# A change to a kernel

A Trainium2 kernel in Tile. Each change is traced through the code before it is run; then its result is given, and at the end why.

## The inputs

From the reference program:

~~~python
D_MODEL = 2048
BATCH = 1
SEQ = 256
DEPTH = 2
GRID_W = 64
POOL_WINDOWS = (2, 4, 8, 16)
POOL_GROUPS = 4
POOL_GROUP_W = D_MODEL // 16
POOL_W = POOL_GROUPS * POOL_GROUP_W
ATT_HEAD_DIM = 128
ATT_HEADS = (D_MODEL - POOL_W) // ATT_HEAD_DIM
ATT_KV_HEADS = 4
ATT_GROUP = ATT_HEADS // ATT_KV_HEADS
Q_W = ATT_HEADS * ATT_HEAD_DIM
KV_W = ATT_KV_HEADS * ATT_HEAD_DIM
Q_BLOCK = 128
ROPE_THETA = 10000.0
AB_IN_W = POOL_W + Q_W + 2 * KV_W
AB_OUT_W = POOL_W + Q_W
MLSTM_HEADS = 8
MLSTM_HEAD_DIM = D_MODEL // MLSTM_HEADS
MLSTM_W = MLSTM_HEADS * MLSTM_HEAD_DIM
MLSTM_CHUNK = 64
C_IN_W = 4 * MLSTM_W + 4 * MLSTM_HEADS
FORGET_BIAS = 3.0
D_FF = 5632
CONV_WIDTH = 3
NORM_EPS = 1e-6
kernel_name = "hybrid_pool_gqa_mlstm_convffn_encoder"
_drawn_inputs = setup_inputs
def setup_inputs(seed: int = 0) -> dict:
    key = jax.random.key(seed)
    ks = jax.random.split(key, 20)
    n_even = (DEPTH + 1) // 2
    n_odd = DEPTH // 2
    f32 = jnp.float32
    def dense(k, shape, fan_in):
        return jax.random.normal(k, shape, f32) * (fan_in ** -0.5)
    def gain(k, shape):
        return 1.0 + 0.02 * jax.random.normal(k, shape, f32)
    x = jax.random.normal(ks[0], (BATCH, SEQ, D_MODEL), f32)
    norm_mix = gain(ks[1], (DEPTH, D_MODEL))
    norm_ffn = gain(ks[2], (DEPTH, D_MODEL))
    w_in_ab = dense(ks[3], (n_even, D_MODEL, AB_IN_W), D_MODEL)
    pool_w = dense(ks[4], (n_even, POOL_GROUPS, POOL_GROUP_W, POOL_GROUP_W), POOL_GROUP_W)
    pool_scale = gain(ks[5], (n_even, POOL_W))
    q_norm = gain(ks[6], (n_even, ATT_HEAD_DIM))
    k_norm = gain(ks[7], (n_even, ATT_HEAD_DIM))
    w_out_ab = dense(ks[8], (n_even, AB_OUT_W, D_MODEL), AB_OUT_W)
    w_in_c = dense(ks[9], (n_odd, D_MODEL, C_IN_W), D_MODEL)
    gate_base = jnp.array([0.0, FORGET_BIAS, 0.0, FORGET_BIAS], f32)[None, :, None]
    b_gate_c = (gate_base + 0.1 * jax.random.normal(ks[10], (n_odd, 4, MLSTM_HEADS), f32)).reshape(
        n_odd, 4 * MLSTM_HEADS
    )
    h_norm_c = gain(ks[11], (n_odd, MLSTM_W))
    w_out_c = dense(ks[12], (n_odd, MLSTM_W, D_MODEL), MLSTM_W)
    w_up = dense(ks[13], (DEPTH, D_MODEL, 2 * D_FF), D_MODEL)
    conv_w = dense(ks[14], (DEPTH, CONV_WIDTH, 2 * D_FF), CONV_WIDTH)
    conv_b = 0.02 * jax.random.normal(ks[15], (DEPTH, 2 * D_FF), f32)
    w_down = dense(ks[16], (DEPTH, D_FF, D_MODEL), D_FF)
    return {
        "x": x,
        "norm_mix": norm_mix,
        "norm_ffn": norm_ffn,
        "w_in_ab": w_in_ab,
        "pool_w": pool_w,
        "pool_scale": pool_scale,
        "q_norm": q_norm,
        "k_norm": k_norm,
        "w_out_ab": w_out_ab,
        "w_in_c": w_in_c,
        "b_gate_c": b_gate_c,
        "h_norm_c": h_norm_c,
        "w_out_c": w_out_c,
        "w_up": w_up,
        "conv_w": conv_w,
        "conv_b": conv_b,
        "w_down": w_down,
    }
def setup_inputs(seed=0):
    import zlib
    import numpy as np
    out = dict(_drawn_inputs(seed))
    spreads = {}
    factors = {'pool_scale': 4.151,
     'q_norm': 8.0,
     'k_norm': 8.0,
     'h_norm_c': 23.05,
     'norm_ffn': 3.138,
     'conv_b': 3.208}
    for name, (base, spread) in spreads.items():
        noise = np.random.default_rng([zlib.crc32(name.encode()), seed]).standard_normal(out[name].shape)
        drawn = base * np.exp(spread * noise) if base else spread * noise
        out[name] = jnp.asarray(drawn.astype(out[name].dtype))
    for name, factor in factors.items():
        out[name] = (out[name] * factor).astype(out[name].dtype)
    return out
~~~

## The kernel

This version passes the check below. Parts that the changes do not touch are left out, as marked.

~~~python
from contextlib import ExitStack
import numpy as np
import concourse.bass as bass
import concourse.tile as tile
from concourse import mybir
from concourse._compat import with_exitstack
F32 = mybir.dt.float32
F32R = mybir.dt.float32r
AF = mybir.ActivationFunctionType
ALU = mybir.AluOpType
AX = mybir.AxisListType
PSUM = bass.MemoryType.PSUM
P = 128
D = 2048
S = 256
KT = D // P
GRID_W = 64
THETA = 10000.0
EPS = 1e-6
HD = 128
HEADS = 12
KVH = 4
GROUP = HEADS // KVH
WINDOWS = (2, 4, 8, 16)
MH = 8
MD = 256
DFF = 5632
FT = DFF // P
FCH = [8, 8, 8, 8, 8, 4]
CH = 8
NEG = -1.0e30
ATT_PARTS = [[4 + h for h in range(8)], [0, 1, 2, 3], [4 + h for h in range(8, 12)]]
ML_PARTS = [list(range(12)), list(range(12, 16))]
C_GAIN = 0
C_ID = 64
C_ONE = C_ID + P
C_CONV = C_ONE + P
C_PSC = C_CONV + 2 * 88 * 4
C_HN = C_PSC + 4
NC_ALL = C_HN + 16
A_QN = 0
A_COS = A_QN + 512
A_PW = A_COS + 512
A_INV = A_PW + 512
NC_ATT = A_INV + 1024
M_MSK = 0
M_BG = M_MSK + 512
NC_ML = M_BG + 32
class Stream:
    def __init__(self, nc, wpool, spool, srcs, load_ahead, split_ahead):
        self.nc, self.wpool, self.spool, self.srcs = nc, wpool, spool, srcs
        self.la, self.sa = load_ahead, split_ahead
        self.w, self.hl = {}, {}
        self.n_load = self.n_split = self.at = 0
    def _load(self):
        i = self.n_load
        w = self.wpool.tile([P, CH * P], F32, tag="w", name=f"w{i}")
        self.nc.sync.dma_start(w, self.srcs[i])
        self.w[i] = w
        self.n_load += 1
    def _split(self):
        i = self.n_split
        w = self.w.pop(i)
        hl = self.spool.tile([P, 2, CH * P], F32R, tag="hl", name=f"hl{i}")
        self.nc.scalar.copy(hl[:, 0, :], w)
        self.nc.vector.tensor_sub(hl[:, 1, :], w, hl[:, 0, :].bitcast(F32))
        self.hl[i] = hl
        self.n_split += 1
    def ahead(self, i):
        n = len(self.srcs)
        while self.n_load < min(n, i + self.la + 1):
            if self.n_load >= self.n_split + self.la - self.sa + 1:
                self._split()
            self._load()
        while self.n_split < min(n, i + self.sa + 1):
            self._split()
    def next(self):
        i = self.at
        self.ahead(i)
        self.at += 1
        return self.hl.pop(i)
@with_exitstack
def trunk(ctx: ExitStack, tc: tile.TileContext, xT, call, catt, cml, wgate, weights, out):
    nc = tc.nc
    v, a, g, pe = nc.vector, nc.scalar, nc.gpsimd, nc.tensor
    def pool(name, bufs, **kw):
        return ctx.enter_context(tc.tile_pool(name=name, bufs=bufs, **kw))
    cp = pool("const", 1)
    xp = pool("xres", 1)
    actp = pool("act", 1)
    wp = pool("wraw", 6)
    sp = pool("wsplit", 4)
    smp = pool("small", 2)
    mmp = pool("mm", 2, space=PSUM)
    psp = pool("ps", 4, space=PSUM)
    cst = cp.tile([P, NC_ALL], F32, tag="call", name="cst")
    a.dma_start(cst[:, :C_CONV], call[:, :C_CONV])
    x = xp.tile([P, KT, S], F32, tag="x", name="x")
    st = Stream(nc, wp, sp, weights, 5, 2)
    for i in range(4):
        nc.sync.dma_start(x[:, 4 * i : 4 * i + 4, :], xT[:, 4 * i : 4 * i + 4, :])
        st.n_load < 3 and st._load()
    a.dma_start(cst[:, C_CONV:], call[:, C_CONV:])
    ident = cst[:, C_ID : C_ID + P]
    ones = cst[:, C_ONE : C_ONE + P]
    def gain(n, k):
        c = C_GAIN + n * KT + k
        return cst[:, c : c + 1]
    def mm(out_, lhsT, rhs, start, stop):
        pe.matmul(out_, lhsT, rhs, start=start, stop=stop, skip_group_check=True)
    def rsqrt(ss, n, scale, name):
        t = smp.tile([P, n], F32, tag=f"rv{n}", name=f"rv_{name}")
        v.tensor_scalar(t, ss, scale, EPS, ALU.mult, ALU.add)
        y = smp.tile([P, n], F32, tag=f"ry{n}", name=f"ry_{name}")
        g.tensor_tensor(y, t, mhalf[:, :n], ALU.pow)
        e = smp.tile([P, n], F32, tag=f"re{n}", name=f"re_{name}")
        v.tensor_mul(e, y, y)
        v.tensor_mul(e, e, t)
        v.tensor_scalar(e, e, -0.5, 1.5, ALU.mult, ALU.add)
        v.tensor_mul(e, e, y)
        return e
    mhalf = cp.tile([P, 8], F32, tag="mhalf", name="mhalf")
    v.memset(mhalf, -0.5)
    class Norm:
        def __init__(self, n):
            self.n = n
            self.xx = actp.tile([P, KT, 2, S], F32R, tag="A", name=f"xx{n}")
            self.acc = smp.tile([P, S], F32, tag="acc", name=f"acc{n}")
            self.done = 0
        def add(self, k, cnt):
            n = self.n
            for j in range(k, k + cnt):
                a.activation(self.xx[:, j, 0, :], x[:, j, :], AF.Copy, scale=gain(n, j))
                v.scalar_tensor_tensor(
                    self.xx[:, j, 1, :], x[:, j, :], gain(n, j),
                    self.xx[:, j, 0, :].bitcast(F32), ALU.mult, ALU.subtract)
                if self.done == 0:
                    a.activation(self.acc, x[:, j, :], AF.Square)
                else:
                    sq = smp.tile([P, S], F32, tag="sq", name=f"sq{n}_{j}")
                    a.activation(sq, x[:, j, :], AF.Square)
                    g.tensor_add(self.acc, self.acc, sq)
                self.done += 1
        def finish(self):
            n = self.n
            pt = psp.tile([P, 512], F32, tag="ps", name=f"nps{n}")
            for t in range(2):
                mm(pt[:, t : t + 1], self.acc[:, t * P : t * P + P], ones[:, 0:1], True, True)
            self.rcol = rsqrt(pt[:, 0:2], 2, 1.0 / D, f"n{n}")
            dg = smp.tile([P, 2, P], F32, tag="sq", name=f"dg{n}")
            for t in range(2):
                v.tensor_scalar_mul(dg[:, t, :], ident, self.rcol[:, t : t + 1])
            pr = psp.tile([P, 512], F32, tag="ps", name=f"npr{n}")
            mm(pr[:, 0:S], ones, dg.rearrange("p a b -> p (a b)"), True, True)
            self.R = smp.tile([P, S], F32, tag="R", name=f"R{n}")
            v.tensor_copy(self.R, pr[:, 0:S])
    def stat_group(act, kts, name):
        ps = mmp.tile([P, 2, 2, S], F32, tag="mm", name=name)
        stat_part(ps, act, kts, True, True)
        return ps
    def stat_part(ps, act, kts, first, last):
        n = len(kts)
        hl = None
        for i, k in enumerate(kts):
            if i % 4 == 0:
                hl = st.next()
            src = act(k)
            for m in range(2):
                c = ((i % 4) * 2 + m) * P
                mm(ps[:, m].rearrange("p a b -> p (a b)"), hl[:, 0, c : c + P],
                   src.rearrange("p a b -> p (a b)"), first and i == 0, False)
                mm(ps[:, m, 1, :], hl[:, 1, c : c + P], src[:, 0, :], False, last and i == n - 1)
    def mov_group(act, name):
        ps = mmp.tile([P, 2, 512], F32, tag="mm", name=name)
        hl = None
        for k in range(KT):
            if k % 2 == 0:
                hl = st.next()
            src = act(k)
            c = (k % 2) * 512
            for t in range(2):
                xh, xl = src[:, 0, t * P : t * P + P], src[:, 1, t * P : t * P + P]
                mm(ps[:, t, :], xh, hl[:, 0, c : c + 512], k == 0, False)
                mm(ps[:, t, :], xh, hl[:, 1, c : c + 512], False, False)
                mm(ps[:, t, :], xl, hl[:, 0, c : c + 512], False, k == KT - 1)
        return ps
    def gather(tp, ps, name):
        tb = tp.tile([P, 2, S], F32, tag="tb", name=f"tb_{name}")
        a.copy(tb, ps[:, :, 1, :])
        v.tensor_add(tb, ps[:, :, 0, :], tb)
        return tb
    def bc(ap, n):
        return ap.unsqueeze(1).to_broadcast([ap.shape[0], n, ap.shape[1]])
    def out_proj(cat, norm, tp, name, parts):
        pss = [mmp.tile([P, 2, 2, S], F32, tag="mm", name=f"op{name}_{i}") for i in range(2)]
        for i, kts in enumerate(parts):
            for ps in pss:
                stat_part(ps, cat, kts, i == 0, i == len(parts) - 1)
        for d2 in range(KT // 2):
            ps = pss[d2] if d2 < 2 else stat_group(cat, sum(parts, []), f"op{name}_{d2}")
            u = gather(tp, ps, f"op{name}_{d2}")
            xs = x[:, 2 * d2 : 2 * d2 + 2, :]
            g.tensor_add(xs, xs, u)
            norm.add(2 * d2, 2)
    def attention_layer(norm, nxt):
        with ExitStack() as es:
            def lp(name, bufs):
                return es.enter_context(tc.tile_pool(name=name, bufs=bufs, reuse_waits="tile"))
            kp, tp, t1p = lp("att_c", 1), lp("att_t", 2), lp("att_1", 1)
            kc = tp.tile([P, A_PW], F32, tag="rot", name="katt")
            a.dma_start(kc, catt[:, :A_PW])
            catb = [actp.tile([P, 8, 2, S], F32R, tag=f"B{i}", name=f"cat{i}") for i in range(2)]
            def cat(k):
                return catb[k // 8][:, k % 8]
            tab = kp.tile([P, 4, 2, P], F32, tag="tab", name="tab")
            for i in range(4):
                gn = kc[:, A_QN + i * P : A_QN + (i + 1) * P]
                tr = kc[:, A_COS + (i % 2) * 2 * P : A_COS + (i % 2 + 1) * 2 * P]
                g.tensor_mul(tab[:, i], tr.rearrange("p (t d) -> p t d", t=2), bc(gn, 2))
            def block(ps, ti, dst, name):
                rot = tp.tile([P, 2, 512], F32, tag="rot", name=f"rot_{name}")
                for t in range(2):
                    q0 = tp.tile([P, 512], F32, tag="q0", name=f"q0_{name}{t}")
                    a.activation(q0, ps[:, t, :], AF.Copy, scale=norm.rcol[:, t : t + 1])
                    sq = t1p.tile([P, 512], F32, tag="qsq", name=f"qsq_{name}{t}")
                    g.tensor_mul(sq, q0, q0)
                    ss = smp.tile([P, 4], F32, tag="qss", name=f"qss_{name}{t}")
                    v.tensor_reduce(ss, sq.rearrange("p (h d) -> p h d", h=4), AX.X, ALU.add)
                    rq = rsqrt(ss, 4, 1.0 / HD, f"q{name}{t}")
                    t2 = t1p.tile([P, 512], F32, tag="qt2", name=f"qt2_{name}{t}")
                    q4 = q0.rearrange("p (h a b c) -> p h a b c", h=4, a=2, b=2)
                    o4 = t2.rearrange("p (h a b c) -> p h a b c", h=4, a=2, b=2)
                    gs = tab[:, ti + 1, t].rearrange("p (a b c) -> p a b c", a=2, b=2)
                    for b in range(2):
                        gb = gs[:, :, b, :].unsqueeze(1).to_broadcast([P, 4, 2, 32])
                        v.tensor_mul(o4[:, :, :, b, :], q4[:, :, :, 1 - b, :], gb)
                    r = rot[:, t, :]
                    g.tensor_mul(r.rearrange("p (h d) -> p h d", h=4),
                                 q0.rearrange("p (h d) -> p h d", h=4), bc(tab[:, ti, t], 4))
                    g.tensor_add(r, r, t2)
                    r4 = r.rearrange("p (h d) -> p h d", h=4)
                    v.tensor_mul(r4, r4, rq.unsqueeze(2).to_broadcast([P, 4, P]))
                for h2 in range(2):
                    tr = psp.tile([P, 2, S], F32, tag="ps", name=f"tr_{name}{h2}")
                    for h in range(2):
                        for t in range(2):
                            c = (2 * h2 + h) * P
                            pe.transpose(tr[:, h, t * P : t * P + P], rot[:, t, c : c + P], ident)
                    d = dst(h2)
                    a.copy(d[:, 0], tr)
                    v.tensor_sub(d[:, 1], tr, d[:, 0].bitcast(F32))
            def head(h, qt, hh, kt, vt):
                kv = h // GROUP
                sc = psp.tile([P, 2, S], F32, tag="ps", name=f"sc{h}")
                for t in range(2):
                    q_h = qt[:, 0, hh, t * P : t * P + P]
                    q_l = qt[:, 1, hh, t * P : t * P + P]
                    mm(sc[:, t, :], q_h, kt[:, 0, kv, :], t == 0, False)
                    mm(sc[:, t, :], q_h, kt[:, 1, kv, :], False, False)
                    mm(sc[:, t, :], q_l, kt[:, 0, kv, :], False, t == 1)
                scale = HD ** -0.5
                mx = smp.tile([P, 2], F32, tag="mx", name=f"mx{h}")
                v.tensor_reduce(mx, sc, AX.X, ALU.max)
                v.tensor_scalar_mul(mx, mx, -scale)
                pr = tp.tile([P, 2, S], F32, tag="pr", name=f"pr{h}")
                sm = smp.tile([P, 2], F32, tag="sm", name=f"sm{h}")
                for t in range(2):
                    a.activation(pr[:, t, :], sc[:, t, :], AF.Exp, bias=mx[:, t : t + 1], scale=scale,
                                 accum_out=sm[:, t : t + 1])
                v.reciprocal(sm, sm)
                for t in range(2):
                    v.tensor_scalar_mul(pr[:, t, :], pr[:, t, :], sm[:, t : t + 1])
                tr = psp.tile([P, 2, S], F32, tag="ps", name=f"ptr{h}")
                for s_ in range(2):
                    for t in range(2):
                        pe.transpose(tr[:, s_, t * P : t * P + P], pr[:, t, s_ * P : s_ * P + P], ident)
                pt = tp.tile([P, 2, 2, S], F32R, tag="pt", name=f"pt{h}")
                a.copy(pt[:, 0], tr)
                v.tensor_sub(pt[:, 1], tr, pt[:, 0].bitcast(F32))
                ov = psp.tile([P, 2, S], F32, tag="ps", name=f"ov{h}")
                for s_ in range(2):
                    v_h = vt[:, 0, s_, kv * P : kv * P + P]
                    v_l = vt[:, 1, s_, kv * P : kv * P + P]
                    mm(ov[:, 0, :], v_h, pt[:, 0, s_, :], s_ == 0, False)
                    mm(ov[:, 0, :], v_h, pt[:, 1, s_, :], False, False)
                    mm(ov[:, 0, :], v_l, pt[:, 0, s_, :], False, s_ == 1)
                c = cat(4 + h)
                a.copy(c[:, 0, :], ov[:, 0, :])
                v.tensor_sub(c[:, 1, :], ov[:, 0, :], c[:, 0, :].bitcast(F32))
            def xx(k):
                return norm.xx[:, k]
            ps = mov_group(xx, "kproj")
            norm.finish()
            kt = kp.tile([P, 2, 4, S], F32R, tag="kt", name="kt")
            block(ps, 2, lambda h2: kt[:, :, 2 * h2 : 2 * h2 + 2, :], "k")
            vt = kp.tile([P, 2, 2, 512], F32R, tag="vt", name="vt")
            for qb in range(3):
                ps = mov_group(xx, f"qproj{qb}")
                qt = [tp.tile([P, 2, 2, S], F32R, tag="qt", name=f"qt{qb}{i}") for i in range(2)]
                block(ps, 0, lambda h2: qt[h2], f"q{qb}")
                if qb == 0:
                    ps = mov_group(xx, "vproj")
                    vf = tp.tile([P, 2, 512], F32, tag="rot", name="vf")
                    for t in range(2):
                        a.activation(vf[:, t, :], ps[:, t, :], AF.Copy, scale=norm.rcol[:, t : t + 1])
                    a.copy(vt[:, 0], vf)
                    v.tensor_sub(vt[:, 1], vf, vt[:, 0].bitcast(F32))
                for hh in range(4):
                    head(qb * 4 + hh, qt[hh // 2], hh % 2, kt, vt)
            pw = tp.tile([P, 4, P], F32, tag="rot", name="pw")
            a.dma_start(pw.rearrange("p g d -> p (g d)"), catt[:, A_PW : A_PW + 512])
            inv = tp.tile([P, 4, S], F32, tag="rot", name="inv")
            a.dma_start(inv.rearrange("p g d -> p (g d)"), catt[:, A_INV:])
            for g2 in range(2):
                ps = stat_group(xx, list(range(KT)), f"pool{g2}")
                u = gather(tp, ps, f"pool{g2}")
                v.tensor_mul(u, u, bc(norm.R, 2))
                py = psp.tile([P, 2, S], F32, tag="ps", name=f"py{g2}")
                for j in range(2):
                    gi = 2 * g2 + j
                    w = WINDOWS[gi]
                    pad = tp.tile([P, S + 16], F32, tag="q0", name=f"pad{gi}")
                    v.memset(pad, 0.0)
                    v.tensor_copy(pad[:, 8 : 8 + S], u[:, j, :])
                    n, ln = 1, S + 16
                    cur = pad
                    while n < w:
                        nx = t1p.tile([P, S + 16], F32, tag=("qsq", "qt2")[n.bit_length() % 2], name=f"w{gi}_{n}")
                        ln -= n
                        v.tensor_add(nx[:, :ln], cur[:, :ln], cur[:, n : n + ln])
                        cur, n = nx, 2 * n
                    o = 8 - w // 2
                    ms = tp.tile([P, S], F32, tag="pr", name=f"ms{gi}")
                    v.tensor_mul(ms, cur[:, o : o + S], inv[:, gi])
                    v.tensor_sub(ms, ms, u[:, j, :])
                    mm(py[:, j, :], pw[:, gi, :], ms, True, True)
                    ys = tp.tile([P, S], F32, tag="pr", name=f"ys{gi}")
                    a.activation(ys, py[:, j, :], AF.Copy, scale=cst[:, C_PSC + gi : C_PSC + gi + 1])
                    c = cat(gi)
                    a.copy(c[:, 0, :], ys)
                    v.tensor_sub(c[:, 1, :], ys, c[:, 0, :].bitcast(F32))
            out_proj(cat, nxt, tp, "0", ATT_PARTS)
    def mlstm_layer(norm, nxt):
        with ExitStack() as es:
            def lp(name, bufs):
                return es.enter_context(tc.tile_pool(name=name, bufs=bufs, reuse_waits="tile"))
            kp, tp, t1p = lp("ml_c", 1), lp("ml_t", 2), lp("ml_1", 1)
            kc = kp.tile([P, NC_ML], F32, tag="kc", name="kml")
            a.dma_start(kc, cml)
            wgf = t1p.tile([P, KT, 32], F32, tag="vf", name="wgf")
            a.dma_start(wgf, wgate)
            wg = t1p.tile([P, KT, 2, 32], F32R, tag="at", name="wg")
            a.copy(wg[:, :, 0, :], wgf)
            v.tensor_sub(wg[:, :, 1, :], wgf, wg[:, :, 0, :].bitcast(F32))
            identr = kp.tile([P, P], F32R, tag="identr", name="identr")
            a.copy(identr, ident)
            catb = [actp.tile([P, 8, 2, S], F32R, tag=f"B{i}", name=f"mcat{i}") for i in range(2)]
            def cat(k):
                return catb[k // 8][:, k % 8]
            def xx(k):
                return norm.xx[:, k]
            def gates():
                ps = psp.tile([P, 2, 2, 32], F32, tag="ps", name="gps")
# ... lines 364 to 371 left out
                gb = kp.tile([P, 2, 32], F32, tag="gb", name="gb")
                a.copy(gb, ps[:, :, 1, :])
                v.tensor_add(gb, ps[:, :, 0, :], gb)
                gp = kp.tile([P, 2, 2, 40], F32, tag="gp", name="gp")
# ... lines 376 to 384 left out
                rows = psp.tile([P, 2, S], F32, tag="ps", name="rows")
# ... lines 386 to 390 left out
                Q = slice(0, 40)
                ra = t1p.tile([40, 4, S], F32, tag="vf", name="rows_a")
                rb = t1p.tile([40, 4, S], F32, tag="at", name="rows_b")
# ... lines 394 to 409 left out
                gr = kp.tile([40, 2, S], F32R, tag="gr", name="gr")
                a.copy(gr[:, 0], gg)
                v.tensor_sub(gr[:, 1], gg, gr[:, 0].bitcast(F32))
                cols = psp.tile([P, 2, 2, 40], F32, tag="ps", name="cols")
# ... lines 414 to 418 left out
                mc = kp.tile([P, 2, 8, 2, 2], F32, tag="mc", name="mc")
# ... lines 420 to 424 left out
            def scaled(ps, name, scale, hl):
                u = gather(tp, ps, name)
                v.scalar_tensor_tensor(u, u, scale, bc(norm.R, 2), ALU.mult, ALU.mult)
                if not hl:
                    return u
                r = tp.tile([P, 2, 2, S], F32R, tag=name[0] + "hl", name=f"hl_{name}")
                a.copy(r[:, 0], u)
                v.tensor_sub(r[:, 1], u, r[:, 0].bitcast(F32))
                return r
# ... lines 434 to 439 left out
            def scores(h, q, kk, gr, mc):
                G = psp.tile([P, 2, S], F32, tag="ps", name=f"G{h}")
# ... lines 442 to 446 left out
                arg = t1p.tile([P, 6 * P], F32, tag="arg", name=f"arg{h}")
# ... lines 448 to 451 left out
                qk = psp.tile([P, 2, S], F32, tag="ps", name=f"qk{h}")
# ... lines 453 to 458 left out
                den = smp.tile([P, 4], F32, tag="den", name=f"den{h}")
# ... lines 460 to 462 left out
                r = smp.tile([P, 4], F32, tag="denr", name=f"denr{h}")
# ... lines 464 to 466 left out
                A = t1p.tile([P, 2, S], F32, tag="Amat", name=f"A{h}")
# ... lines 468 to 472 left out
                tr = psp.tile([P, 2, S], F32, tag="ps", name=f"atr{h}")
# ... lines 474 to 476 left out
                at = t1p.tile([P, 2, 2, S], F32R, tag="at", name=f"at{h}")
# ... lines 478 to 480 left out
            def values(h, at, vt, hh):
                av = psp.tile([P, 2, MD], F32, tag="ps", name=f"av{h}")
# ... lines 483 to 489 left out
                ss = smp.tile([P, 2], F32, tag="hss", name=f"hss{h}")
                hn = t1p.tile([P, 2, MD], F32, tag="hn", name=f"hn{h}")
# ... lines 492 to 497 left out
            def gated(h, hn, og):
                tr = psp.tile([P, 2, S], F32, tag="ps", name=f"htr{h}")
                for e in range(2):
                    for t in range(2):
                        pe.transpose(tr[:, e, t * P : t * P + P], hn[:, t, e * P : e * P + P], ident)
                y = t1p.tile([P, 2, S], F32, tag="y", name=f"y{h}")
                for e in range(2):
                    c = C_HN + 2 * h + e
                    v.scalar_tensor_tensor(y[:, e, :], tr[:, e, :], cst[:, c : c + 1], og[:, e, :],
                                           ALU.mult, ALU.mult)
                dst = catb[h // 4][:, (2 * h) % 8 : (2 * h) % 8 + 2]
                a.copy(dst[:, :, 0, :], y)
                v.tensor_sub(dst[:, :, 1, :], y, dst[:, :, 0, :].bitcast(F32))
            gr = mc = None
            for hp in range(MH // 2):
                ps = mov_group(xx, f"mv{hp}")
                if hp == 0:
                    norm.finish()
                vf = t1p.tile([P, 2, 512], F32, tag="vf", name=f"mvf{hp}")
                for t in range(2):
                    a.activation(vf[:, t, :], ps[:, t, :], AF.Copy, scale=norm.rcol[:, t : t + 1])
                vt = t1p.tile([P, 2, 2, 512], F32R, tag="vt", name=f"mvt{hp}")
                a.copy(vt[:, 0], vf)
                v.tensor_sub(vt[:, 1], vf, vt[:, 0].bitcast(F32))
                if hp == 0:
                    gr, mc = gates()
                for hh in range(2):
                    h = 2 * hp + hh
                    q = scaled(stat_group(xx, list(range(KT)), f"mq{h}"), f"q{h}", MD ** -0.5, True)
                    kk = scaled(stat_group(xx, list(range(KT)), f"mk{h}"), f"k{h}", 1.0, True)
                    at = scores(h, q, kk, gr, mc)
                    hn = values(h, at, vt, hh)
                    o = scaled(stat_group(xx, list(range(KT)), f"mo{h}"), f"o{h}", 1.0, False)
                    og = t1p.tile([P, 2, S], F32, tag="og", name=f"og{h}")
                    a.activation(og, o, AF.Exp, scale=-1.0)
                    g.tensor_scalar_add(og, og, 1.0)
                    v.reciprocal(og, og)
                    gated(h, hn, og)
            out_proj(cat, nxt, tp, "1", ML_PARTS)
    def ffn_layer(layer, norm, nxt):
        with ExitStack() as es:
            def lp(name, bufs):
                return es.enter_context(tc.tile_pool(name=name, bufs=bufs, reuse_waits="tile"))
            tp = lp(f"ff{layer}", 2)
            def cw(tl, j):
                c = C_CONV + layer * 88 * 4 + tl * 4 + j
                return cst[:, c : c + 1]
            def xx(k):
                return norm.xx[:, k]
            def up(f, gt, i):
                ps = stat_group(xx, list(range(KT)), f"up{layer}_{f}")
                if f == 0:
                    norm.finish()
                u = gather(tp, ps, f"up{layer}_{f}")
                g.tensor_mul(u, u, bc(norm.R, 2))
                y = tp.tile([P, 2, S], F32, tag="y", name=f"y{layer}_{f}")
                for j in range(2):
                    tl = f + j * FT
                    a.activation(y[:, j, :], u[:, j, :], AF.Identity, scale=cw(tl, 1), bias=cw(tl, 3))
                    v.scalar_tensor_tensor(y[:, j, 1:S], u[:, j, 0 : S - 1], cw(tl, 0), y[:, j, 1:S],
                                           ALU.mult, ALU.add)
                    v.scalar_tensor_tensor(y[:, j, 0 : S - 1], u[:, j, 1:S], cw(tl, 2), y[:, j, 0 : S - 1],
                                           ALU.mult, ALU.add)
                s_ = tp.tile([P, S], F32, tag="silu", name=f"s{layer}_{f}")
                a.activation(s_, y[:, 0, :], AF.Silu)
                v.tensor_mul(s_, s_, y[:, 1, :])
                a.copy(gt[:, i, 0, :], s_)
                v.tensor_sub(gt[:, i, 1, :], s_, gt[:, i, 0, :].bitcast(F32))
            def down_evac(u, d0, last):
                xs = x[:, d0 : d0 + 2, :]
                if last and nxt is None:
                    v.tensor_add(xs, xs, u)
                    nc.sync.dma_start(out[:, d0 : d0 + 2, :], xs)
                    return
                g.tensor_add(xs, xs, u)
                if last:
                    nxt.add(d0, 2)
            def down(c, gt, last):
                for d2 in range(KT // 2):
                    ps = stat_group(lambda k: gt[:, k], list(range(FCH[c])), f"dn{layer}_{c}_{d2}")
                    down_evac(gather(tp, ps, f"dn{layer}_{c}_{d2}"), 2 * d2, last)
            f, gts = 0, []
            for c, n in enumerate(FCH):
                gt = actp.tile([P, 8, 2, S], F32R, tag=f"B{c % 2}", name=f"g{layer}_{c}")
                gts.append(gt)
                for i in range(n):
                    up(f, gt, i)
                    f += 1
                if c:
                    down(c - 1, gts[c - 1], False)
            down(len(FCH) - 1, gts[-1], True)
# ... lines 589 to 597 left out
def _stat(w, kts):
    k = len(kts)
    t = w.reshape(k, P, 2, P)[:, :, :, :]
    return t.reshape(k // 4, 4, P, 2, P).transpose(0, 2, 1, 3, 4).reshape(k // 4, P, CH * P)
def _mov(w):
    return w.reshape(KT // 2, 2, P, 512).transpose(0, 2, 1, 3).reshape(KT // 2, P, CH * P)
def _out_chunks(w, parts):
    t = w.reshape(KT, P, D)
    def some(kts, c):
        return _stat(t[kts][:, :, c : c + 256].reshape(len(kts) * P, 256), kts)
    out = [some(kts, c) for kts in parts for c in (0, 256)]
    return np.concatenate(out + [some(sum(parts, []), c) for c in range(512, D, 256)])
def _att_chunks(w_in, w_out):
    pool_w, q_w = 512, HEADS * HD
    cols = [pool_w + q_w, pool_w, pool_w + q_w + 512, pool_w + 512, pool_w + 1024]
    a = [_mov(w_in[:, c : c + 512]) for c in cols]
    a += [_stat(w_in[:, c : c + 256], range(KT)) for c in (0, 256)]
    return np.concatenate(a), _out_chunks(w_out, ATT_PARTS)
def _ml_chunks(w_in, w_out):
    a = []
    for hp in range(MH // 2):
        a.append(_mov(w_in[:, 2 * D + hp * 512 : 2 * D + hp * 512 + 512]))
        for h in (2 * hp, 2 * hp + 1):
            for part in (0, 1, 3):
                c = part * D + h * MD
                a.append(_stat(w_in[:, c : c + 256], range(KT)))
    return np.concatenate(a), _out_chunks(w_out, ML_PARTS)
def _up_chunks(w):
    t = w.reshape(KT // 4, 4, P, 2, FT, P)
    return np.ascontiguousarray(t.transpose(4, 0, 2, 1, 3, 5)).reshape(FT * (KT // 4), P, CH * P)
def _down_chunks(w):
    out, k0 = [], 0
    for n in FCH:
        rows = w[k0 * P : (k0 + n) * P]
        out += [_stat(rows[:, c : c + 256], range(n)) for c in range(0, D, 256)]
        k0 += n
    return np.concatenate(out)
def _ffn_order():
    seq, u, d = [], 0, 0
    for c, n in enumerate(FCH):
        seq += [("u", u + i) for i in range(4 * n)]
        u += 4 * n
        if c:
            m = FCH[c - 1] // 4 * 8
            seq += [("d", d + i) for i in range(m)]
            d += m
    m = FCH[-1] // 4 * 8
    seq += [("d", d + i) for i in range(m)]
    return seq
def _constants():
    rows = S // GRID_W
    row = np.repeat(np.arange(rows), GRID_W).astype(np.float32)
    col = np.tile(np.arange(GRID_W), rows).astype(np.float32)
    half = HD // 2
    inv = (1.0 / (np.float32(THETA) ** (np.arange(0, half, 2, dtype=np.float32) / np.float32(half)))).astype(np.float32)
# ... lines 653 to 655 left out
    sign = np.tile(np.repeat(np.array([-1.0, 1.0], np.float32), 32), 2)
# ... lines 657 to 668 left out
def kernel(**inputs):
# ... lines 670 to 674 left out
    def per_part(vec):
        return vec.reshape(-1, P).T
# ... lines 677 to 680 left out
        parts = [per_part(i["conv_w"][l, j]) for j in range(3)] + [per_part(i["conv_b"][l])]
        conv.append(np.stack(parts, axis=2).reshape(P, 88 * 4))
# ... lines 683 to 686 left out
    def rolled(vec):
        return vec.reshape(2, 2, 32)[:, ::-1].reshape(HD)
    def rep(vec):
        return np.broadcast_to(vec.reshape(1, -1), (P, vec.size))
    qn, kn = i["q_norm"][0], i["k_norm"][0]
    catt = np.concatenate(
        [rep(qn), rep(rolled(qn)), rep(kn), rep(rolled(kn)), cs,
         i["pool_w"][0].transpose(1, 0, 2).reshape(P, 512), invc], axis=1)
# ... lines 695 to 709 left out
    t = {k: nc.dram_tensor(f"in_{k}", val.shape, F32, kind="ExternalInput").ap() for k, val in arrays.items()}
    o = nc.dram_tensor("out", (P, KT, S), F32, kind="ExternalOutput").ap()
    def chunks(name):
        return [t[name][j] for j in range(arrays[name].shape[0])]
    def ffn(l):
        u, d = chunks(f"up{l}"), chunks(f"dn{l}")
        return [(u if w == "u" else d)[j] for w, j in _ffn_order()]
    weights = chunks("a_in") + chunks("a_out") + ffn(0) + chunks("m_in") + chunks("m_out") + ffn(1)
    with tile.TileContext(nc, schedule_with_timeline_sim=True) as tc:
        trunk(tc, t["xT"], t["call"], t["catt"], t["cml"], t["wgate"], weights, o)
    r = _run(nc, [{f"in_{k}": val for k, val in arrays.items()}], core_ids=[0])
    y = r.results[0]["out"]
    return np.ascontiguousarray(y.transpose(1, 0, 2).reshape(D, S).T).reshape(1, S, D)
~~~

## The check

Each version is built for the chip and then run in the instruction-level simulator with its race detector on. The run must end, and the outputs must be finite and agree with the reference within bounds. A version can fail by a data race, a semaphore race, a deadlock, NaN or inf, wrong values, a read of memory that it has not written, or a refusal by the build. The simulator fills memory that was never written with NaN and refuses most reads of bytes that still belong to an earlier tile. Tile gives a tile its slot at its first write; tiles of one tag take their slots in the order in which the code first writes them, while other ready work may be reordered; a deadlock over slots is found when the kernel is built.

## Change 1, to the kernel above

~~~diff
--- before.py
+++ after.py
@@ -79,6 +79,29 @@
         self.ahead(i)
         self.at += 1
         return self.hl.pop(i)
+class Weave:
+    def __init__(self):
+        self.t, self.q = 0.0, []
+    def add(self, gen, delay=0.0):
+        e = [self.t + delay, gen]
+        self.q.append(e)
+        return e
+    def _run(self, e):
+        try:
+            e[0] = self.t + next(e[1])
+        except StopIteration:
+            self.q.remove(e)
+    def tick(self, dt):
+        self.t += dt
+        for e in self.q:
+            if e[0] <= self.t:
+                self._run(e)
+                break
+    def until(self, done):
+        while self.q and not done():
+            e = min(self.q, key=lambda e: e[0])
+            self.t = max(self.t, e[0])
+            self._run(e)
 @with_exitstack
 def trunk(ctx: ExitStack, tc: tile.TileContext, xT, call, catt, cml, wgate, weights, out):
     nc = tc.nc
@@ -91,6 +114,7 @@
     wp = pool("wraw", 6)
     sp = pool("wsplit", 4)
     smp = pool("small", 2)
+    sm1 = pool("small1", 1)
     mmp = pool("mm", 2, space=PSUM)
     psp = pool("ps", 4, space=PSUM)
     cst = cp.tile([P, NC_ALL], F32, tag="call", name="cst")
@@ -101,6 +125,7 @@
         nc.sync.dma_start(x[:, 4 * i : 4 * i + 4, :], xT[:, 4 * i : 4 * i + 4, :])
         st.n_load < 3 and st._load()
     a.dma_start(cst[:, C_CONV:], call[:, C_CONV:])
+    wv = Weave()
     ident = cst[:, C_ID : C_ID + P]
     ones = cst[:, C_ONE : C_ONE + P]
     def gain(n, k):
@@ -125,7 +150,7 @@
         def __init__(self, n):
             self.n = n
             self.xx = actp.tile([P, KT, 2, S], F32R, tag="A", name=f"xx{n}")
-            self.acc = smp.tile([P, S], F32, tag="acc", name=f"acc{n}")
+            self.acc = sm1.tile([P, S], F32, tag="acc", name=f"acc{n}")
             self.done = 0
         def add(self, k, cnt):
             n = self.n
@@ -147,13 +172,18 @@
             for t in range(2):
                 mm(pt[:, t : t + 1], self.acc[:, t * P : t * P + P], ones[:, 0:1], True, True)
             self.rcol = rsqrt(pt[:, 0:2], 2, 1.0 / D, f"n{n}")
+            yield 2.5
             dg = smp.tile([P, 2, P], F32, tag="sq", name=f"dg{n}")
             for t in range(2):
                 v.tensor_scalar_mul(dg[:, t, :], ident, self.rcol[:, t : t + 1])
+            yield 1.0
             pr = psp.tile([P, 512], F32, tag="ps", name=f"npr{n}")
             mm(pr[:, 0:S], ones, dg.rearrange("p a b -> p (a b)"), True, True)
-            self.R = smp.tile([P, S], F32, tag="R", name=f"R{n}")
+            self.R = sm1.tile([P, S], F32, tag="R", name=f"R{n}")
             v.tensor_copy(self.R, pr[:, 0:S])
+        def finish_now(self):
+            for _ in self.finish():
+                pass
     def stat_group(act, kts, name):
         ps = mmp.tile([P, 2, 2, S], F32, tag="mm", name=name)
         stat_part(ps, act, kts, True, True)
@@ -170,6 +200,7 @@
                 mm(ps[:, m].rearrange("p a b -> p (a b)"), hl[:, 0, c : c + P],
                    src.rearrange("p a b -> p (a b)"), first and i == 0, False)
                 mm(ps[:, m, 1, :], hl[:, 1, c : c + P], src[:, 0, :], False, last and i == n - 1)
+            wv.tick(0.645)
     def mov_group(act, name):
         ps = mmp.tile([P, 2, 512], F32, tag="mm", name=name)
         hl = None
@@ -183,6 +214,7 @@
                 mm(ps[:, t, :], xh, hl[:, 0, c : c + 512], k == 0, False)
                 mm(ps[:, t, :], xh, hl[:, 1, c : c + 512], False, False)
                 mm(ps[:, t, :], xl, hl[:, 0, c : c + 512], False, k == KT - 1)
+            wv.tick(1.29)
         return ps
     def gather(tp, ps, name):
         tb = tp.tile([P, 2, S], F32, tag="tb", name=f"tb_{name}")
@@ -191,9 +223,10 @@
         return tb
     def bc(ap, n):
         return ap.unsqueeze(1).to_broadcast([ap.shape[0], n, ap.shape[1]])
-    def out_proj(cat, norm, tp, name, parts):
+    def out_proj(cat, norm, tp, name, parts, ready):
         pss = [mmp.tile([P, 2, 2, S], F32, tag="mm", name=f"op{name}_{i}") for i in range(2)]
         for i, kts in enumerate(parts):
+            ready(i)
             for ps in pss:
                 stat_part(ps, cat, kts, i == 0, i == len(parts) - 1)
         for d2 in range(KT // 2):
@@ -219,27 +252,35 @@
                 g.tensor_mul(tab[:, i], tr.rearrange("p (t d) -> p t d", t=2), bc(gn, 2))
             def block(ps, ti, dst, name):
                 rot = tp.tile([P, 2, 512], F32, tag="rot", name=f"rot_{name}")
+                ss = smp.tile([P, 8], F32, tag="qss", name=f"qss_{name}")
+                sqs = []
                 for t in range(2):
                     q0 = tp.tile([P, 512], F32, tag="q0", name=f"q0_{name}{t}")
                     a.activation(q0, ps[:, t, :], AF.Copy, scale=norm.rcol[:, t : t + 1])
-                    sq = t1p.tile([P, 512], F32, tag="qsq", name=f"qsq_{name}{t}")
-                    g.tensor_mul(sq, q0, q0)
-                    ss = smp.tile([P, 4], F32, tag="qss", name=f"qss_{name}{t}")
-                    v.tensor_reduce(ss, sq.rearrange("p (h d) -> p h d", h=4), AX.X, ALU.add)
-                    rq = rsqrt(ss, 4, 1.0 / HD, f"q{name}{t}")
-                    t2 = t1p.tile([P, 512], F32, tag="qt2", name=f"qt2_{name}{t}")
+                    for h in range(4):
+                        sq = t1p.tile([P, S + 16], F32, tag="w", name=f"qsq_{name}{t}{h}")
+                        a.activation(sq[:, :P], ps[:, t, h * P : h * P + P], AF.Square,
+                                     scale=norm.rcol[:, t : t + 1], accum_out=ss[:, 4 * t + h : 4 * t + h + 1])
+                    r = rot[:, t, :]
+                    g.tensor_mul(r.rearrange("p (h d) -> p h d", h=4),
+                                 q0.rearrange("p (h d) -> p h d", h=4), bc(tab[:, ti, t], 4))
                     q4 = q0.rearrange("p (h a b c) -> p h a b c", h=4, a=2, b=2)
+                    t2 = t1p.tile([P, 512], F32, tag=f"qt2{t}", name=f"qt2_{name}{t}")
                     o4 = t2.rearrange("p (h a b c) -> p h a b c", h=4, a=2, b=2)
                     gs = tab[:, ti + 1, t].rearrange("p (a b c) -> p a b c", a=2, b=2)
                     for b in range(2):
                         gb = gs[:, :, b, :].unsqueeze(1).to_broadcast([P, 4, 2, 32])
                         v.tensor_mul(o4[:, :, :, b, :], q4[:, :, :, 1 - b, :], gb)
-                    r = rot[:, t, :]
-                    g.tensor_mul(r.rearrange("p (h d) -> p h d", h=4),
-                                 q0.rearrange("p (h d) -> p h d", h=4), bc(tab[:, ti, t], 4))
-                    g.tensor_add(r, r, t2)
-                    r4 = r.rearrange("p (h d) -> p h d", h=4)
-                    v.tensor_mul(r4, r4, rq.unsqueeze(2).to_broadcast([P, 4, P]))
+                    sqs.append(t2)
+                yield 2.5
+                rq = rsqrt(ss, 8, 1.0 / HD, f"q{name}")
+                for t in range(2):
+                    g.tensor_add(rot[:, t, :], rot[:, t, :], sqs[t])
+                yield 5.0
+                for t in range(2):
+                    r4 = rot[:, t, :].rearrange("p (h d) -> p h d", h=4)
+                    v.tensor_mul(r4, r4, rq[:, 4 * t : 4 * t + 4].unsqueeze(2).to_broadcast([P, 4, P]))
+                yield 2.5
                 for h2 in range(2):
                     tr = psp.tile([P, 2, S], F32, tag="ps", name=f"tr_{name}{h2}")
                     for h in range(2):
@@ -249,6 +290,7 @@
                     d = dst(h2)
                     a.copy(d[:, 0], tr)
                     v.tensor_sub(d[:, 1], tr, d[:, 0].bitcast(F32))
+                    yield 1.0
             def head(h, qt, hh, kt, vt):
                 kv = h // GROUP
                 sc = psp.tile([P, 2, S], F32, tag="ps", name=f"sc{h}")
@@ -269,7 +311,8 @@
                                  accum_out=sm[:, t : t + 1])
                 v.reciprocal(sm, sm)
                 for t in range(2):
-                    v.tensor_scalar_mul(pr[:, t, :], pr[:, t, :], sm[:, t : t + 1])
+                    a.activation(pr[:, t, :], pr[:, t, :], AF.Copy, scale=sm[:, t : t + 1])
+                yield 5.0
                 tr = psp.tile([P, 2, S], F32, tag="ps", name=f"ptr{h}")
                 for s_ in range(2):
                     for t in range(2):
@@ -277,6 +320,9 @@
                 pt = tp.tile([P, 2, 2, S], F32R, tag="pt", name=f"pt{h}")
                 a.copy(pt[:, 0], tr)
                 v.tensor_sub(pt[:, 1], tr, pt[:, 0].bitcast(F32))
+                yield 3.5
+                while "v" not in done:
+                    yield 1.0
                 ov = psp.tile([P, 2, S], F32, tag="ps", name=f"ov{h}")
                 for s_ in range(2):
                     v_h = vt[:, 0, s_, kv * P : kv * P + P]
@@ -287,59 +333,80 @@
                 c = cat(4 + h)
                 a.copy(c[:, 0, :], ov[:, 0, :])
                 v.tensor_sub(c[:, 1, :], ov[:, 0, :], c[:, 0, :].bitcast(F32))
+                done.add(h)
             def xx(k):
                 return norm.xx[:, k]
-            ps = mov_group(xx, "kproj")
-            norm.finish()
+            done = set()
             kt = kp.tile([P, 2, 4, S], F32R, tag="kt", name="kt")
-            block(ps, 2, lambda h2: kt[:, :, 2 * h2 : 2 * h2 + 2, :], "k")
             vt = kp.tile([P, 2, 2, 512], F32R, tag="vt", name="vt")
-            for qb in range(3):
-                ps = mov_group(xx, f"qproj{qb}")
+            def k_block(ps):
+                fin = norm.finish()
+                yield next(fin)
+                yield from block(ps, 2, lambda h2: kt[:, :, 2 * h2 : 2 * h2 + 2, :], "k")
+                yield from fin
+            def q_block(ps, qb, gap):
                 qt = [tp.tile([P, 2, 2, S], F32R, tag="qt", name=f"qt{qb}{i}") for i in range(2)]
-                block(ps, 0, lambda h2: qt[h2], f"q{qb}")
-                if qb == 0:
-                    ps = mov_group(xx, "vproj")
-                    vf = tp.tile([P, 2, 512], F32, tag="rot", name="vf")
-                    for t in range(2):
-                        a.activation(vf[:, t, :], ps[:, t, :], AF.Copy, scale=norm.rcol[:, t : t + 1])
-                    a.copy(vt[:, 0], vf)
-                    v.tensor_sub(vt[:, 1], vf, vt[:, 0].bitcast(F32))
+                yield from block(ps, 0, lambda h2: qt[h2], f"q{qb}")
                 for hh in range(4):
-                    head(qb * 4 + hh, qt[hh // 2], hh % 2, kt, vt)
+                    wv.add(head(qb * 4 + hh, qt[hh // 2], hh % 2, kt, vt), gap * hh)
+            def pool_group(ps, g2):
+                u = gather(tp, ps, f"pool{g2}")
+                v.tensor_mul(u, u, bc(norm.R, 2))
+                yield 0.6
+                mss = []
+                for j in range(2):
+                    gi = 2 * g2 + j
+                    w = WINDOWS[gi]
+                    eng = (v, g)[gi == 2]
+                    pad = tp.tile([P, S + 16], F32, tag="q0", name=f"pad{gi}")
+                    g.memset(pad, 0.0)
+                    g.tensor_copy(pad[:, 8 : 8 + S], u[:, j, :])
+                    n, ln = 1, S + 16
+                    cur = pad
+                    while n < w:
+                        nx = t1p.tile([P, S + 16], F32, tag=("w", f"qt2{j}")[n.bit_length() % 2],
+                                      name=f"w{gi}_{n}")
+                        ln -= n
+                        eng.tensor_add(nx[:, :ln], cur[:, :ln], cur[:, n : n + ln])
+                        cur, n = nx, 2 * n
+                    o = 8 - w // 2
+                    ms = tp.tile([P, S], F32, tag="pr", name=f"ms{gi}")
+                    eng.tensor_mul(ms, cur[:, o : o + S], inv[:, gi])
+                    eng.tensor_sub(ms, ms, u[:, j, :])
+                    mss.append(ms)
+                    yield 1.0
+                yield 3.0
+                py = psp.tile([P, 2, S], F32, tag="ps", name=f"py{g2}")
+                for j in range(2):
+                    gi = 2 * g2 + j
+                    mm(py[:, j, :], pw[:, gi, :], mss[j], True, True)
+                    ys = tp.tile([P, S], F32, tag="pr", name=f"ys{gi}")
+                    a.activation(ys, py[:, j, :], AF.Copy, scale=cst[:, C_PSC + gi : C_PSC + gi + 1])
+                    c = cat(gi)
+                    a.copy(c[:, 0, :], ys)
+                    v.tensor_sub(c[:, 1, :], ys, c[:, 0, :].bitcast(F32))
+                done.add(f"pool{g2}")
+            wv.add(k_block(mov_group(xx, "kproj")), 1.0)
+            wv.add(q_block(mov_group(xx, "qproj0"), 0, 5.5))
+            ps = mov_group(xx, "vproj")
+            vf = tp.tile([P, 2, 512], F32, tag="rot", name="vf")
+            for t in range(2):
+                a.activation(vf[:, t, :], ps[:, t, :], AF.Copy, scale=norm.rcol[:, t : t + 1])
+            a.copy(vt[:, 0], vf)
+            v.tensor_sub(vt[:, 1], vf, vt[:, 0].bitcast(F32))
+            done.add("v")
+            for qb in (1, 2):
+                wv.add(q_block(mov_group(xx, f"qproj{qb}"), qb, (5.5, 4.5)[qb - 1]))
             pw = tp.tile([P, 4, P], F32, tag="rot", name="pw")
             a.dma_start(pw.rearrange("p g d -> p (g d)"), catt[:, A_PW : A_PW + 512])
             inv = tp.tile([P, 4, S], F32, tag="rot", name="inv")
             a.dma_start(inv.rearrange("p g d -> p (g d)"), catt[:, A_INV:])
             for g2 in range(2):
-                ps = stat_group(xx, list(range(KT)), f"pool{g2}")
-                u = gather(tp, ps, f"pool{g2}")
-                v.tensor_mul(u, u, bc(norm.R, 2))
-                py = psp.tile([P, 2, S], F32, tag="ps", name=f"py{g2}")
-                for j in range(2):
-                    gi = 2 * g2 + j
-                    w = WINDOWS[gi]
-                    pad = tp.tile([P, S + 16], F32, tag="q0", name=f"pad{gi}")
-                    v.memset(pad, 0.0)
-                    v.tensor_copy(pad[:, 8 : 8 + S], u[:, j, :])
-                    n, ln = 1, S + 16
-                    cur = pad
-                    while n < w:
-                        nx = t1p.tile([P, S + 16], F32, tag=("qsq", "qt2")[n.bit_length() % 2], name=f"w{gi}_{n}")
-                        ln -= n
-                        v.tensor_add(nx[:, :ln], cur[:, :ln], cur[:, n : n + ln])
-                        cur, n = nx, 2 * n
-                    o = 8 - w // 2
-                    ms = tp.tile([P, S], F32, tag="pr", name=f"ms{gi}")
-                    v.tensor_mul(ms, cur[:, o : o + S], inv[:, gi])
-                    v.tensor_sub(ms, ms, u[:, j, :])
-                    mm(py[:, j, :], pw[:, gi, :], ms, True, True)
-                    ys = tp.tile([P, S], F32, tag="pr", name=f"ys{gi}")
-                    a.activation(ys, py[:, j, :], AF.Copy, scale=cst[:, C_PSC + gi : C_PSC + gi + 1])
-                    c = cat(gi)
-                    a.copy(c[:, 0, :], ys)
-                    v.tensor_sub(c[:, 1, :], ys, c[:, 0, :].bitcast(F32))
-            out_proj(cat, nxt, tp, "0", ATT_PARTS)
+                wv.add(pool_group(stat_group(xx, list(range(KT)), f"pool{g2}"), g2))
+            need = [set(range(8)), {"pool0", "pool1"}, set(range(8, 12))]
+            def ready(i):
+                wv.until(lambda: need[i] <= done)
+            out_proj(cat, nxt, tp, "0", ATT_PARTS, ready)
     def mlstm_layer(norm, nxt):
         with ExitStack() as es:
             def lp(name, bufs):
@@ -512,7 +579,7 @@
             for hp in range(MH // 2):
                 ps = mov_group(xx, f"mv{hp}")
                 if hp == 0:
-                    norm.finish()
+                    norm.finish_now()
                 vf = t1p.tile([P, 2, 512], F32, tag="vf", name=f"mvf{hp}")
                 for t in range(2):
                     a.activation(vf[:, t, :], ps[:, t, :], AF.Copy, scale=norm.rcol[:, t : t + 1])
@@ -533,7 +600,7 @@
                     g.tensor_scalar_add(og, og, 1.0)
                     v.reciprocal(og, og)
                     gated(h, hn, og)
-            out_proj(cat, nxt, tp, "1", ML_PARTS)
+            out_proj(cat, nxt, tp, "1", ML_PARTS, lambda i: None)
     def ffn_layer(layer, norm, nxt):
         with ExitStack() as es:
             def lp(name, bufs):
@@ -547,7 +614,7 @@
             def up(f, gt, i):
                 ps = stat_group(xx, list(range(KT)), f"up{layer}_{f}")
                 if f == 0:
-                    norm.finish()
+                    norm.finish_now()
                 u = gather(tp, ps, f"up{layer}_{f}")
                 g.tensor_mul(u, u, bc(norm.R, 2))
                 y = tp.tile([P, 2, S], F32, tag="y", name=f"y{layer}_{f}")
@@ -715,7 +782,7 @@
         u, d = chunks(f"up{l}"), chunks(f"dn{l}")
         return [(u if w == "u" else d)[j] for w, j in _ffn_order()]
     weights = chunks("a_in") + chunks("a_out") + ffn(0) + chunks("m_in") + chunks("m_out") + ffn(1)
-    with tile.TileContext(nc, schedule_with_timeline_sim=True) as tc:
+    with tile.TileContext(nc) as tc:
         trunk(tc, t["xT"], t["call"], t["catt"], t["cml"], t["wgate"], weights, o)
     r = _run(nc, [{f"in_{k}": val for k, val in arrays.items()}], core_ids=[0])
     y = r.results[0]["out"]
~~~

### Trace

**1. Hunks in order.**
- `Weave`: a Python-time queue of generators, advanced by `tick` and `until`.
- Pool `small1` (1 buf): takes `acc` and `R` out of `small`.
- `Norm.finish` becomes a generator. `finish_now` drains it.
- `stat_part` ticks 0.645 per k; `mov_group` ticks 1.29 per k.
- `out_proj` takes `ready(i)`.
- `block`: one `ss` of [P,8]; squares on ScalarE with `accum_out`, tag `w`; t2 tags `qt20`/`qt21`; it now yields.
- `head`: normalisation by `a.activation`; yields; `done`.
- Driver: `k_block`, `q_block` and `pool_group` are queued. `pw` and `inv` (tag `rot`) are loaded after the qproj2 matmuls.
- mLSTM and FFN call `finish_now`. `schedule_with_timeline_sim` is dropped.

Lines of attention_layer may be left out, as may `gates`, `scores` and `values`; the steps use only printed lines.

**2. New operands.** `rsqrt(ss, 8, ...)` slices `mhalf[:, :n]`, and `mhalf` is [P, 8], so n=8 fits. The Squares read PSUM on ScalarE and write SBUF, with `accum_out` columns 4t+h running from 0 to 7. Pool's `g.memset`, `g.tensor_copy` and `eng.tensor_add` touch only `pad`, `u`, `nx`, `ms` and `inv`, all in SBUF. That respects the Trainium skill's PSUM page, which bars GpSimd from PSUM. These are legal.

**3. Is `rcol` written before `block` reads it?** `k_block` does `yield next(fin)` first, which runs through `self.rcol = rsqrt(...)`. `R` comes from `yield from fin`. By hand: kproj ends at t=20.64 and `k_block` is due at 21.64. Inside qproj0 it runs at 21.93 (rcol), 24.51 (copies, squares), 27.09 (rsqrt), 32.25, 34.83, 36.12, 37.41 (dg) and 38.70 (R). All of that lands before the end of qproj0 at 41.28, so the names exist before `q_block` and `pool_group` need them.

**4. First q block.** It is added at 41.28. In vproj, `rot_q0` is written at 42.57, the transposes run at 52.89 and 54.18, and the heads are queued at 55.47, 60.97, 66.47 and 71.97. Head 0 runs its scores at 56.76 and its `pt` at 61.92. vproj ends at 61.92, `vf` and `vt` are written, and "v" enters `done`. Could `ov` read `vt` unwritten? `while "v" not in done` closes that.

**5. Heads 0-3 in qproj1.** Head 1 has scores at 63.21; head 0 `ov` at 65.79; head 2 scores at 67.08; head 1 `pt` at 68.37. At 67.08 `pr0` has already been transposed, so only `pr1` and `pr2` are live over two `pr` slots. Head 3 scores come at 74.82, after head 2's transposes at 73.53. Each `ps` bank is written and read within one segment. No trouble in this stretch.

**6. PSUM `mm` slots.** The order is kproj, qproj0, vproj, qproj1, qproj2, pool0, pool1, with two slots. In code, each producer's readers come before the second tile after it. The readers of qproj2 are in `q_block` 2, which starts inside pool0; `pool1` is written after them. The Square and `q0` copies do not themselves read `rot`, so this tag alone makes no loop.

**7. `rot` slots.** `tp` has 2 bufs. First writes in code order:
- `katt`, `rot_k`, `rot_q0`, `vf` are each released by readers already issued.
- `rot_q1` is first written at 85.14 in qproj2 (head 3 `ov` takes the tick at 83.85). Its transposes run at 95.46 and 96.75.
- qproj2 ends at 103.20. `wv.add(q_block(mov_group(...)))` only creates generator 2; its body has not started.
- The next lines run at once: `a.dma_start(pw...)` and `a.dma_start(inv...)`. `pw` takes the slot of `vf`, and `inv` takes that of `rot_q1`.
- `rot_q2` is written only when generator 2 is ticked.

When does that tick come? In pool0 at 103.845, head 5 (due 103.54) goes ahead in list order. At 104.49 head 4 (due 104.33) runs. At 105.135 generator 2, due 103.20, runs its first segment. So `rot_q2` is the eighth `rot` tile, behind `pw` and `inv`, where the earlier kernel wrote all its blocks' `rot` before either.

**8. Who frees a `rot` slot for `rot_q2`?** `pw` is last read by `mm(py[:, j, :], pw[:, gi, :], mss[j], True, True)` at gi=3. `inv` is last read by `eng.tensor_mul(ms, cur[:, o : o + S], inv[:, gi])` at gi=3. Both sit in `pool_group` 1, whose generator is queued after the pool1 stat group. Late release is only a delay if `pool_group` can proceed without `rot_q2`. Ready work may be reordered, so that is the question to settle.

**9. Does `pool_group` depend on `rot_q2`?** `pad` has tag `q0` in `tp`, two slots. In code order `q0_q20` and `q0_q21` (105.135) come before `pad0`, `pad1`, `pad2` and `pad3`. Both `q0` tiles can be filled, since ScalarE needs only PSUM and `rcol`. Each is read by the t2 multiplies and by `g.tensor_mul(r..., q0..., bc(tab...))`, whose output is `rot[:, t, :]` of `rot_q2`. The t=0 multiply is the first write of `rot_q2` and needs a `rot` slot; the t=1 multiply writes the same tile. So neither `q0` is released before `rot_q2` has its slot.

The chain is:
- `rot_q2` waits for `pw` or `inv` to be released.
- Either release needs `ms3`, which needs `pad3` (`cur` starts at `pad`).
- `pad3` follows `pad0`, and `pad0` needs a `q0` slot.
- Both `q0` slots wait for multiplies into `rot_q2`.

This is a closed cycle. Priority cannot open it, because first writes within a tag keep code order and every edge is a data or slot edge.

**10. Could another order arise from the ticks?** Generator 2 would have to start after `pool_group` finishes, or before `pw`. The tick times are fixed Python numbers. It starts at the third tick of pool0, while `pool_group` 0 is added only after sixteen ticks. The order is the same in every build.

**11. Remaining places.** `ready(i)` drains `wv` to {0-7}, the pools and {8-11}; names match `done.add`. The two `op0` tiles have their first write after `ready(0)`. `acc` with one buffer passes from norm to norm after `finish`. The mLSTM and FFN drains keep their old order.

**12. Forecast.** Legality and written-before-read hold. The one certain fault is the cycle of `rot` (`pw`, `inv`, `rot_q2`) with `q0` (`q0_q2x`, `pad`), present on every schedule and met while slots are assigned at build. The build is expected to report a deadlock.

Verdict before the run: it deadlocks (chance of passing: 4 in 100).

### Result

The version deadlocked.

~~~text
DeadlockException: Deadlock detected!
Tile rot_q2_1296 (needed by I-1308, InstTensorTensor from kernel.py::265) is waiting for a slot of tag 'rot' of pool 'att_t' (bufs=2); all of that tag's slots are held by inv_1249, pw_1247.
Tile pad0_1516 (needed by I-1517, InstMemset from kernel.py::362) is waiting for a slot of tag 'q0' of pool 'att_t' (bufs=2); all of that tag's slots are held by q0_q20_1298, q0_q21_1312.
Tile hl54_1871 (needed by I-1872, InstTensorCopy from kernel.py::65) is waiting for a slot of tag 'hl' of pool 'wsplit' (bufs=4); all of that tag's slots are held by hl49_1610, hl51_1729, hl52_1775, hl53_1816.
Tile w60_1958 (needed by I-1959, InstDMACopy from kernel.py::58) is waiting for a slot of tag 'w' of pool 'wraw' (bufs=6); all of that tag's slots are held by w54_1727, w55_1773, w56_1814, w57_1869, w58_1890, w59_1937.
If the tiles on a line above must be live at the same time, raise bufs= for their tag or give some of them another tag.
  line 785, in kernel: with tile.TileContext(nc) as tc:
~~~

## Trying a fix

Step 9 found it: `rot_q2_1296` waits on `inv_1249` and `pw_1247`, `pad0_1516` on `q0_q20_1298` and `q0_q21_1312`; the `hl54_1871` and `w60_1958` lines follow from that. A repair must put `rot_q2` before `pw` and `inv`; moving the loads behind pool0's matmuls needs no space.

~~~diff
--- before.py
+++ after.py
@@ -398,10 +398,12 @@
             for qb in (1, 2):
                 wv.add(q_block(mov_group(xx, f"qproj{qb}"), qb, (5.5, 4.5)[qb - 1]))
-            pw = tp.tile([P, 4, P], F32, tag="rot", name="pw")
-            a.dma_start(pw.rearrange("p g d -> p (g d)"), catt[:, A_PW : A_PW + 512])
-            inv = tp.tile([P, 4, S], F32, tag="rot", name="inv")
-            a.dma_start(inv.rearrange("p g d -> p (g d)"), catt[:, A_INV:])
             for g2 in range(2):
-                wv.add(pool_group(stat_group(xx, list(range(KT)), f"pool{g2}"), g2))
+                ps = stat_group(xx, list(range(KT)), f"pool{g2}")
+                if g2 == 0:
+                    pw = tp.tile([P, 4, P], F32, tag="rot", name="pw")
+                    a.dma_start(pw.rearrange("p g d -> p (g d)"), catt[:, A_PW : A_PW + 512])
+                    inv = tp.tile([P, 4, S], F32, tag="rot", name="inv")
+                    a.dma_start(inv.rearrange("p g d -> p (g d)"), catt[:, A_INV:])
+                wv.add(pool_group(ps, g2))
             need = [set(range(8)), {"pool0", "pool1"}, set(range(8, 12))]
             def ready(i):
~~~

`rot_q2` is first written at tick 105.135; pool0 ends at 113.52, so `pw` and `inv` now follow it. `inv` may wait for the q2 transposes at 116.10 and 117.39, which need neither `pad` nor `ms`. The `pr` order pr7, ms0, ms1, pr8, ys0, ys1 and the four `ps` slots close no loop by hand. Space is unchanged. The remaining risk is a race or wrong value that the build stop hid. Chance of passing: 82 in 100.

The patched version passed the check.

The pass confirms that the printed cycle is gone and that no checked fault lay behind it; the patched version was not run on a chip. The patch cures the fault and keeps the weave. It gives up the early loads of `pw` and `inv`, which the code now places after pool0's matmuls. "A repair must put `rot_q2` before `pw` and `inv`" is too strong: a third `rot` buffer, or another tag for `pw` or `inv`, given space, also opens the loop.

## Why change 1 failed

Tiles of one tag are first written in code order, and a slot is freed only after its last reader. The first rule comes from the given Tile rules; the generator queue fixes the order in Python, before any scheduling. Reordering ready work therefore could not open the cycle.

Before the change, every `block` ran to its end before `pw` and `inv` were written, so no later `rot` tile stood behind them.

On a chip. The build stops while the instructions are being ordered, so no program exists and nothing reaches a chip.

The trace in hindsight. The forecast was right, by the real cause. Step 9 decided it, naming the holders and waiters of the message's first two lines, and step 7's order supplied the base. The result settles step 8's open question whether `pool_group` could go on without `rot_q2`: it could not. Step 10's condition that generator 2 start before `pw` is what the patched version brings about, and it passed, values included. Its other condition, a start after `pool_group` finishes, is stricter than needed: a start after the code of `ms3` is enough, since `inv` is then released without `rot_q2`. No deciding step rested on left-out lines or a guess.

To carry over. When a change moves first writes, as queued generators do, list the first writes of each shared tag in the new order. Then check that the tiles written ahead of a delayed tile, such as `pw` and `inv` ahead of `rot_q2`, do not hold every slot of its tag while their own last readers wait, directly or through another tag, for work that needs the delayed tile.
